# A change to a kernel

A Trainium2 kernel in Tile. Each change is traced through the code before it is run; then its result is given, and at the end why.

## The inputs

From the reference program:

~~~python
D_MODEL = 2048
BATCH = 1
SEQ = 256
DEPTH = 1
GRID_W = 64
HEAD_DIM = 128
N_Q_HEADS = 16
N_KV_HEADS = 4
Q_BLOCK = 128
ROPE_THETA = 10000.0
ROPE_AXIS_DIM = HEAD_DIM // 2
HGRN_HEADS = D_MODEL // 128
HGRN_EXPAND = 128
HGRN_HEAD_V = D_MODEL // HGRN_HEADS
HGRN_CHUNK = 64
D_FF = 4 * D_MODEL
PLE_DIM = 256
EPS = 1e-6
ATTN_Q = N_Q_HEADS * HEAD_DIM
ATTN_KV = N_KV_HEADS * HEAD_DIM
HGRN_K = HGRN_HEADS * HGRN_EXPAND
HGRN_V = HGRN_HEADS * HGRN_HEAD_V
IN_SPLITS = (ATTN_Q, ATTN_KV, ATTN_KV, HGRN_K, HGRN_K, HGRN_K, HGRN_V, HGRN_V, D_MODEL, D_MODEL)
D_IN = ATTN_Q + 2 * ATTN_KV + 3 * HGRN_K + 2 * HGRN_V + 2 * D_MODEL
kernel_name = "hybrid_gqa_axialrope_hgrn2_bidir_gated_merge"
_drawn_inputs = setup_inputs
def setup_inputs(seed: int = 0) -> dict:
    key = jax.random.key(seed)
    ks = jax.random.split(key, 20)
    f32 = jnp.float32
    nrm = lambda k, shape, scale: jax.random.normal(k, shape, f32) * scale
    gain = lambda k, shape: 1.0 + 0.05 * jax.random.normal(k, shape, f32)
    return {
        "x": jax.random.normal(ks[0], (BATCH, SEQ, D_MODEL), f32),
        "p": jax.random.normal(ks[1], (DEPTH, BATCH, SEQ, PLE_DIM), f32),
        "g_mix": gain(ks[2], (DEPTH, D_MODEL)),
        "w_in": nrm(ks[3], (DEPTH, D_MODEL, D_IN), D_MODEL ** -0.5),
        "g_q": gain(ks[4], (DEPTH, HEAD_DIM)),
        "g_k": gain(ks[5], (DEPTH, HEAD_DIM)),
        "w_o_attn": nrm(ks[6], (DEPTH, ATTN_Q, D_MODEL), ATTN_Q ** -0.5),
        "hgrn_lb": nrm(ks[7], (DEPTH + 1, 2, HGRN_K), 0.5),
        "g_hgrn": gain(ks[8], (DEPTH, HGRN_HEAD_V)),
        "w_o_hgrn": nrm(ks[9], (DEPTH, HGRN_V, D_MODEL), HGRN_V ** -0.5),
        "w_out": nrm(ks[10], (DEPTH, D_MODEL, D_MODEL), D_MODEL ** -0.5),
        "g_mlp": gain(ks[11], (DEPTH, D_MODEL)),
        "w_up": nrm(ks[12], (DEPTH, D_MODEL, D_FF), D_MODEL ** -0.5),
        "w_down": nrm(ks[13], (DEPTH, D_FF, D_MODEL), D_FF ** -0.5),
        "g_ple": gain(ks[14], (DEPTH, D_MODEL)),
        "w_ple_gate": nrm(ks[15], (DEPTH, D_MODEL, D_MODEL), D_MODEL ** -0.5),
        "w_ple": nrm(ks[16], (DEPTH, PLE_DIM, D_MODEL), PLE_DIM ** -0.5),
        "g_final": gain(ks[17], (D_MODEL,)),
    }
def setup_inputs(seed=0):
    import zlib
    import numpy as np
    out = dict(_drawn_inputs(seed))
    spreads = {}
    factors = {'g_q': 8.0, 'g_k': 8.0, 'hgrn_lb': 3.826, 'g_hgrn': 3.318, 'g_ple': 26.018}
    for name, (base, spread) in spreads.items():
        noise = np.random.default_rng([zlib.crc32(name.encode()), seed]).standard_normal(out[name].shape)
        drawn = base * np.exp(spread * noise) if base else spread * noise
        out[name] = __import__('jax').numpy.asarray(drawn.astype(out[name].dtype))
    for name, factor in factors.items():
        out[name] = (out[name] * factor).astype(out[name].dtype)
    return out
~~~

## The kernel

This version passes the check below.

~~~python
import numpy as np
import concourse.bass as bass
from concourse import mybir
F32 = mybir.dt.float32
F32R = mybir.dt.float32r
U8 = mybir.dt.uint8
AF = mybir.ActivationFunctionType
ALU = mybir.AluOpType
AX = mybir.AxisListType
PSUM = bass.MemoryType.PSUM
P = 128
D = 2048
S = 256
KT = D // P
NT = S // P
HD = 128
EPS = 1e-6
GROUPS = ["k", "v", "q0", "q1", "q2", "q3"] + [f"{c}{j}" for c in "igab" for j in range(4)]
LEVELS = (1, 2, 4, 8, 16, 32, 64)
MOV_AHEAD = 2
PREP_AHEAD = 1
def build(tc, xT, xtok, pT, gains, gfin_in, ropet, ident_in, masks_in, ghg_in, lb_in,
          w_mov, w_st, w_oa, w_oh, w_out, w_up, w_dn, w_pg, w_ple, out):
    nc = tc.nc
    act, dve, pool, pe, sp = nc.scalar, nc.vector, nc.gpsimd, nc.tensor, nc.sync
    def view(t, off, dims):
        return bass.AP(t.tensor, t.offset + off, [list(t.ap[0])] + [list(d) for d in dims])
    MLP = ("u0", "u1", "d0", "u2", "d1", "u3", "d2", "d3")
    order = []
    def plan(arr, n, j):
        order.extend((arr, j, c) for c in range(n))
    for g in GROUPS[:6]:
        plan("in", 4, GROUPS.index(g))
    for j in range(4):
        for g in "ig":
            plan("in", 4, GROUPS.index(f"{g}{j}"))
        for h in range(4 * j, 4 * j + 4):
            order.extend(("st", 3 * h + a) for a in range(3))
    for j in range(4):
        plan("in", 4, GROUPS.index(f"a{j}"))
        plan("oa", 4, j)
        plan("in", 4, GROUPS.index(f"b{j}"))
        plan("oh", 4, j)
    for j in range(4):
        plan("out", 4, j)
    for step in MLP:
        c = int(step[1])
        if step[0] == "u":
            order.extend(("up", 16 * c + f) for f in range(16))
        else:
            for j in range(4):
                plan("dn", 4, 4 * c + j)
    order += [("ple", 0), ("ple", 1)]
    for j in range(4):
        plan("pg", 4, j)
    aps = {"in": w_mov, "st": w_st, "oa": w_oa, "oh": w_oh, "out": w_out, "up": w_up, "dn": w_dn, "pg": w_pg,
           "ple": w_ple}
    import contextlib
    with contextlib.ExitStack() as es:
        def open_pool(name, bufs=1, **kw):
            st = contextlib.ExitStack()
            p = st.enter_context(tc.tile_pool(name=name, bufs=bufs, **kw))
            return p, st
        cst, st_ = open_pool("cst"); es.enter_context(st_)
        wraw, st_ = open_pool("wraw"); es.enter_context(st_)
        com, st_ = open_pool("com"); es.enter_context(st_)
        big, st_ = open_pool("big", 6); es.enter_context(st_)
        psg, st_ = open_pool("psg", 4, space=PSUM); es.enter_context(st_)
        psm, st_ = open_pool("psm", 4, space=PSUM); es.enter_context(st_)
        cnt = [0]
        def nm(s):
            cnt[0] += 1
            return f"{s}_{cnt[0]}"
        def bigt(dt, shape):
            return big.tile(shape, dt, tag="big", name=nm("big"))
        def gps():
            return psg.tile([P, 512], F32, tag="g", name=nm("g"))
        def mps():
            return psm.tile([P, 512], F32, tag="m", name=nm("m"))
        raws, preps = {}, {}
        pos = [0, 0, 0]
        def load(i):
            key = order[i]
            r = wraw.tile([P, 2048], F32, tag="raw", bufs=3, name=nm("raw"))
            src = aps[key[0]][key[1:]]
            if i == 0:
                sp.dma_start(r[:, :1024], src[:, :1024])
                sp.dma_start(r[:, 1024:], src[:, 1024:])
            else:
                sp.dma_start(r, src)
            raws[i] = r
        def prep(i):
            r = raws.pop(i)
            his, los = [], []
            for hf in range(2):
                sl = r[:, hf * 1024:(hf + 1) * 1024]
                hi = wraw.tile([P, 1024], F32R, tag="hi", bufs=4, name=nm("hi"))
                lo = wraw.tile([P, 1024], F32R, tag="lo", bufs=4, name=nm("lo"))
                act.activation(hi, sl, AF.Copy)
                dve.tensor_tensor(lo, sl, hi, ALU.subtract)
                his.append(hi)
                los.append(lo)
            preps[i] = (his, los)
        def next_w(key):
            i = pos[0]
            assert order[i] == key, (order[i], key)
            while pos[1] < min(len(order), i + 1 + MOV_AHEAD):
                load(pos[1]); pos[1] += 1
            while pos[2] < min(len(order), i + 1 + PREP_AHEAD):
                prep(pos[2]); pos[2] += 1
            pos[0] += 1
            return preps.pop(i)
        clock = [0.0]
        woven = []
        def weave(gen):
            woven.append([gen, 0.0])
        def advance(entry):
            try:
                entry[1] = clock[0] + next(entry[0])
            except StopIteration:
                woven.remove(entry)
        def tick(us):
            clock[0] += us
            for entry in list(woven):
                if clock[0] >= entry[1]:
                    advance(entry)
                    break
        def flush():
            while woven:
                advance(min(woven, key=lambda en: en[1]))
        def wsl(w, k, n):
            per = 1024 // n
            t = w[k // per]
            o = (k % per) * n
            return t[:, o:o + n]
        def xs(X, k):
            return X[k // 8][:, k % 8]
        def gemm_st(key, X, last=None):
            his, los = next_w(key)
            ps = gps()
            for k in range(KT):
                if k == 12 and last:
                    last()
                x = xs(X, k)
                pe.matmul(ps, wsl(his, k, P), x, start=k == 0, stop=False)
                pe.matmul(ps[:, :S], wsl(los, k, P), x[:, 0, :], start=False, stop=k == KT - 1)
                tick(0.327)
            return ps
        def merge(ps, z):
            act.activation(z, ps[:, S:], AF.Copy)
            dve.tensor_tensor(z, ps[:, :S], z, ALU.add)
            return z
        def gemm_mov(arr, j, X, last=None):
            ps = [gps() for _ in range(NT)]
            for c in range(4):
                if c == 3 and last:
                    last()
                his, los = next_w((arr, j, c))
                for a, ws in ((0, his), (1, his), (0, los)):
                    for kk in range(4):
                        k = 4 * c + kk
                        for t in range(NT):
                            pe.matmul(ps[t], xs(X, k)[:, a, t * P:(t + 1) * P], wsl(ws, kk, 512),
                                      start=k == 0 and a == 0 and ws is his, stop=k == KT - 1 and ws is los)
                        tick(0.433)
            return ps
        def proj(g, X):
            return gemm_mov("in", GROUPS.index(g), X)
        def to_T(srcs, X, e0, gain=None):
            yield 2.5
            for e in (e0, e0 + 2):
                tp = mps()
                for a in range(2):
                    for t in range(NT):
                        o = (e - e0 + a) * P
                        pe.transpose(tp[:, a * S + t * P:a * S + (t + 1) * P], srcs[t][:, o:o + P], ident)
                if gain is None:
                    dst = X[e // 8][:, e % 8:e % 8 + 2]
                    tv = tp.rearrange("p (e t) -> p e t", e=2)
                    act.activation(dst[:, :, 0, :], tv, AF.Copy)
                    dve.tensor_tensor(dst[:, :, 1, :], tv, dst[:, :, 0, :], ALU.subtract)
                else:
                    for a in range(2):
                        dst, tv, g = xs(X, e + a), tp[:, a * S:(a + 1) * S], gain[:, e + a:e + a + 1]
                        act.activation(dst[:, 0, :], tv, AF.Copy, scale=g)
                        dve.scalar_tensor_tensor(dst[:, 1, :], tv, g, dst[:, 0, :], ALU.mult, ALU.subtract)
                yield 0.5
        def ctile(shape, dt=F32):
            n = nm("c")
            return cst.tile(shape, dt, tag=n, name=n)
        ph1, st1 = open_pool("ph1", side="right")
        def t1(shape, tag, bufs=1, dt=F32):
            return ph1.tile(shape, dt, tag=tag, bufs=bufs, name=nm(tag))
        gn = ctile([P, 4, KT])
        ident = ctile([P, P])
        ones = ctile([P, 1])
        nhalf = ctile([P, 8])
        masks = ctile([P, len(LEVELS), P], U8)
        ghg = ctile([P, HD])
        lbt = ctile([P, 2, 2, KT])
        rp = t1([P, 2, 2 * NT, HD], "qT")
        mkf = t1([P, len(LEVELS), P], "pt")
        xf = bigt(F32, [P, KT, S])
        xg = bigt(F32, [P, KT, S])
        Hx = [bigt(F32R, [P, 8, 2, S]) for _ in range(2)]
        Hm = [bigt(F32R, [P, 8, 2, S]) for _ in range(2)]
        acc = t1([P, S], "acc")
        quarter = lambda X, qd: X[qd // 2][:, 4 * (qd % 2):4 * (qd % 2) + 4]
        def load_x(qd):
            sp.dma_start(xf[:, 4 * qd:4 * qd + 4], xT[:, 4 * qd:4 * qd + 4])
        def split(X, src, qd):
            hq = quarter(X, qd)
            act.activation(hq[:, :, 0, :], src, AF.Copy)
            dve.tensor_tensor(hq[:, :, 1, :], src, hq[:, :, 0, :], ALU.subtract)
        def scale_x(qd, eng):
            q4 = slice(4 * qd, 4 * qd + 4)
            eng.tensor_tensor(xg[:, q4], xf[:, q4], gn[:, 0, q4].unsqueeze(2).to_broadcast([P, 4, S]), ALU.mult)
            split(Hx, xg[:, q4], qd)
        dve.memset(ones, 1.0)
        dve.memset(nhalf, -0.5)
        sp.dma_start(gn, gains)
        load_x(0)
        load(0)
        load_x(1)
        load_x(2)
        load(1)
        load_x(3)
        pos[1] = 2
        scale_x(0, dve)
        prep(0)
        scale_x(1, dve)
        scale_x(2, pool)
        prep(1)
        scale_x(3, pool)
        pos[2] = 2
        def rsq(outt, v, n):
            pool.tensor_tensor(outt, v, nhalf[:, :n], ALU.pow)
        def token_r(acc, rt):
            ps = mps()
            for t in range(NT):
                pe.matmul(ps[:, t:t + 1], acc[:, t * P:(t + 1) * P], ones, start=True, stop=True)
            dve.tensor_scalar(rt, ps[:, :NT], 1.0 / D, EPS, ALU.mult, ALU.add)
            rsq(rt, rt, NT)
        def bcast_r(rt, R):
            ps = mps()
            for t in range(NT):
                pe.matmul(ps[:, t * P:(t + 1) * P], rt[:, t:t + 1].to_broadcast([P, P]), ident,
                          start=True, stop=True)
            dve.tensor_copy(R, ps[:, :S])
        rtok = ctile([P, NT])
        rtok_s = ctile([P, NT])
        R0 = t1([P, S], "R0")
        ropeg = t1([P, 2, 2, NT, HD], "ropeg")
        lmx = ctile([P, 2, KT])
        lex = ctile([P, 2, 2, KT])
        lsum = ctile([P, 2, KT])
        low = ctile([P, 2, KT])
        oml = ctile([P, 2, KT])
        def setup():
            for ap, src in ((ident, ident_in), (rp, ropet), (mkf, masks_in), (ghg, ghg_in), (lbt, lb_in)):
                sp.dma_start(ap, src)
            yield 5.0
            for qd in range(4):
                sq = xf[:, 4 * qd:4 * qd + 4]
                act.activation(sq, sq, AF.Square)
                pool.tensor_tensor(sq[:, 0:2], sq[:, 0:2], sq[:, 2:4], ALU.add)
                if qd == 0:
                    pool.tensor_tensor(acc, sq[:, 0], sq[:, 1], ALU.add)
                else:
                    pool.tensor_tensor(sq[:, 0], sq[:, 0], sq[:, 1], ALU.add)
                    pool.tensor_tensor(acc, acc, sq[:, 0], ALU.add)
                yield 2.0
            yield 4.0
            token_r(acc, rtok)
            dve.tensor_scalar(rtok_s, rtok, HD ** -0.5, None, ALU.mult)
            for w in (1, 0):
                for t in range(NT):
                    for a in range(2):
                        pool.tensor_tensor(ropeg[:, w, a, t], rp[:, 0, NT * a + t], rp[:, 1, 2 * w + a], ALU.mult)
            yield 8.0
            bcast_r(rtok, R0)
            dve.tensor_copy(masks, mkf)
            for qd in range(4):
                xq = xg[:, 4 * qd:4 * qd + 4]
                pool.tensor_tensor(xq, xq, R0.unsqueeze(1).to_broadcast([P, 4, S]), ALU.mult)
                split(Hm, xq, qd)
                yield 3.0
            dve.tensor_tensor(lmx, lbt[:, 0], lbt[:, 1], ALU.max)
            dve.tensor_tensor(lex, lbt, lmx.unsqueeze(1).to_broadcast([P, 2, 2, KT]), ALU.subtract)
            act.activation(lex, lex, AF.Exp)
            dve.tensor_tensor(lsum, lex[:, 0], lex[:, 1], ALU.add)
            dve.reciprocal(lsum, lsum)
            dve.tensor_tensor(low, lex[:, 0], lsum, ALU.mult)
            dve.tensor_tensor(oml, lex[:, 1], lsum, ALU.mult)
        def heads_T(ps, w, tag):
            zas = []
            for t in range(NT):
                ss = t1([P, 4], "ss", 2)
                scr = t1([P, HD], "scr", 2)
                for h in range(4):
                    act.activation(scr, ps[t][:, h * HD:(h + 1) * HD], AF.Square,
                                   scale=rtok_s[:, t:t + 1], accum_out=ss[:, h:h + 1])
                rs = t1([P, 4], "rs", 2)
                dve.tensor_scalar(rs, ss, EPS, None, ALU.add)
                rsq(rs, rs, 4)
                dve.tensor_scalar(rs, rs, rtok[:, t:t + 1], None, ALU.mult)
                zn = com.tile([P, 4, HD], F32, tag="ya", bufs=2, name=nm("zn"))
                for h in range(4):
                    act.activation(zn[:, h], ps[t][:, h * HD:(h + 1) * HD], AF.Copy, scale=rs[:, h:h + 1])
                za = t1([P, 4, HD], "za", 2)
                zb = t1([P, 4, HD], "zb", 1)
                cg = ropeg[:, w, 0, t].unsqueeze(1).to_broadcast([P, 4, HD])
                dve.tensor_tensor(za, zn, cg, ALU.mult)
                zs = view(zn, HD // 2, [[HD, 4], [-HD // 2, 2], [1, HD // 2]])
                sg = view(ropeg[:, w, 1, t], 0, [[0, 4], [HD // 2, 2], [1, HD // 2]])
                dve.tensor_tensor(zb.rearrange("p h (a b) -> p h a b", a=2), zs, sg, ALU.mult)
                dve.tensor_tensor(za, za, zb, ALU.add)
                zas.append(za)
            yield 6.0
            dstT = t1([P, 4, 2, S], tag, 1, F32R)
            for t in range(NT):
                tp = mps()
                for h in range(4):
                    pe.transpose(tp[:, h * P:(h + 1) * P], zas[t][:, h], ident)
                tv = tp.rearrange("p (h t) -> p h t", h=4)
                hi, lo = (dstT[:, :, a, t * P:(t + 1) * P] for a in range(2))
                act.activation(hi, tv, AF.Copy)
                dve.tensor_tensor(lo, tv, hi, ALU.subtract)
                yield 1.0
            return dstT
        kT = None
        def make_kT(ps):
            nonlocal kT
            kT = yield from heads_T(ps, 1, "kT")
        va = t1([P, NT, 2, 512], "va", 1, F32R)
        TERMS = ((0, 0), (1, 0), (0, 1))
        SC = HD ** -0.5
        def attend(j, ps):
            qT = yield from heads_T(ps, 0, "qT")
            probs, pts = {}, {}
            for i in range(6):
                if i < 4:
                    sc = mps()
                    for t in range(NT):
                        for n, (a, b) in enumerate(TERMS):
                            pe.matmul(sc[:, t * S:(t + 1) * S], qT[:, i, a, t * P:(t + 1) * P], kT[:, j, b],
                                      start=n == 0, stop=n == 2)
                    mx = t1([P, NT], "mx", 2)
                    dve.tensor_reduce(mx, sc.rearrange("p (t s) -> p t s", t=NT), AX.X, ALU.max)
                    dve.tensor_scalar(mx, mx, -SC, None, ALU.mult)
                    pr = com.tile([P, NT, S], F32, tag="yb", bufs=2, name=nm("pr"))
                    sm = t1([P, NT], "sm", 2)
                    for t in range(NT):
                        act.activation(pr[:, t], sc[:, t * S:(t + 1) * S], AF.Exp, bias=mx[:, t:t + 1], scale=SC,
                                       accum_out=sm[:, t:t + 1])
                    dve.reciprocal(sm, sm)
                    for t in range(NT):
                        dve.tensor_scalar(pr[:, t], pr[:, t], sm[:, t:t + 1], None, ALU.mult)
                    probs[i] = pr
                    yield 1.0
                if 0 <= i - 2 < 4:
                    pt = pts.pop(i - 2)
                    av = mps()
                    for s in range(NT):
                        for n, (a, b) in enumerate(TERMS):
                            pe.matmul(av[:, :S], va[:, s, a, j * HD:(j + 1) * HD], pt[:, s, b],
                                      start=s == n == 0, stop=s == NT - 1 and n == 2)
                    o = xs(OA, 4 * j + i - 2)
                    act.activation(o[:, 0, :], av[:, :S], AF.Copy)
                    dve.tensor_tensor(o[:, 1, :], av[:, :S], o[:, 0, :], ALU.subtract)
                    yield 1.0
                if 0 <= i - 1 < 4:
                    pr = probs.pop(i - 1)
                    tp = mps()
                    for s in range(NT):
                        for t in range(NT):
                            pe.transpose(tp[:, s * S + t * P:s * S + (t + 1) * P], pr[:, t, s * P:(s + 1) * P], ident)
                    pt = t1([P, NT, 2, S], "pt", 1, F32R)
                    tv = tp.rearrange("p (s t) -> p s t", s=NT)
                    act.activation(pt[:, :, 0], tv, AF.Copy)
                    dve.tensor_tensor(pt[:, :, 1], tv, pt[:, :, 0], ALU.subtract)
                    pts[i - 1] = pt
                yield 3.0
        weave(setup())
        ps = proj("k", Hx)
        weave(make_kT(ps))
        ps = proj("v", Hx)
        for t in range(NT):
            act.activation(va[:, t, 0], ps[t], AF.Copy, scale=rtok[:, t:t + 1])
            dve.scalar_tensor_tensor(va[:, t, 1], ps[t], rtok[:, t:t + 1], va[:, t, 0], ALU.mult, ALU.subtract)
        OA = [bigt(F32R, [P, 8, 2, S]) for _ in range(2)]
        for j in range(4):
            weave(attend(j, proj(f"q{j}", Hx)))
        ps_i0 = proj("i0", Hm)
        flush()
        st1.close()
        ph2, st2 = open_pool("ph2", side="right")
        def t2(shape, tag, bufs=2, dt=F32):
            return ph2.tile(shape, dt, tag=tag, bufs=bufs, name=nm(tag))
        OH = [bigt(F32R, [P, 8, 2, S]) for _ in range(2)]
        def scan_head(h, q, T, vi, gg):
            hh = h % 4
            KK = t2([P, 2, S], "KK")
            dve.tensor_scalar(KK, T, -1.0, 1.0, ALU.mult, ALU.add)
            KS = t2([P, S], "KS", 1)
            pool.tensor_tensor(KS, KK[:, 0], KK[:, 1], ALU.add)
            QQ = t2([P, 2, S], "QQ")
            dve.tensor_tensor(QQ, q.unsqueeze(1).to_broadcast([P, 2, S]), view(T, S, [[-S, 2], [1, S]]), ALU.mult)
            SD = t2([P, NT, P], "SD")
            tiles = lambda ap: ap[:, :S].rearrange("p (t s) -> p t s", t=NT)
            def merged(t, off, L, n):
                return view(t, off, [[2 * L, n], [S + L, 2], [1, L]])
            def keys(L):
                kc = t2([P, S], "kc")
                act.activation(kc.rearrange("p (n a b) -> p n a b", a=2, b=L), merged(KK, 0, L, S // (2 * L)), AF.Copy)
                return kc
            kc = keys(1)
            yield 4.5
            for li, L in enumerate(LEVELS):
                pl = mps()
                for t in range(NT):
                    pe.matmul(pl[:, t * P:(t + 1) * P], kc[:, t * P:(t + 1) * P], merged(QQ, t * P, L, P // (2 * L)),
                              start=True, stop=True)
                nb = S // L
                kv, qv = merged(KK, 0, L, nb // 2), merged(QQ, 0, L, nb // 2)
                dve.tensor_tensor(kv, kv, view(T, 1, [[2, nb // 2], [nb - 1, 2], [0, L]]), ALU.mult)
                if L < 64:
                    kc = keys(2 * L)
                dve.tensor_tensor(qv, qv, view(T, nb + 1, [[2, nb // 2], [-(nb + 1), 2], [0, L]]), ALU.mult)
                if li == 0:
                    act.activation(SD, tiles(pl), AF.Copy)
                else:
                    dve.copy_predicated(SD, masks[:, li].unsqueeze(1).to_broadcast([P, NT, P]), tiles(pl))
                if L < 64:
                    Tn = t2([P, 2, nb // 2], f"T{2 * L}", 1)
                    pool.tensor_tensor(Tn, view(T, 0, [[nb, 2], [2, nb // 2]]),
                                       view(T, 1, [[nb, 2], [2, nb // 2]]), ALU.mult)
                    T = Tn
                yield 3.0 if L == 1 else 2.0
            pd = mps()
            for t in range(NT):
                pe.matmul(pd[:, t * P:(t + 1) * P], KS[:, t * P:(t + 1) * P], q[:, t * P:(t + 1) * P],
                          start=True, stop=True)
            dve.copy_predicated(SD, masks[:, 0].unsqueeze(1).to_broadcast([P, NT, P]), tiles(pd))
            yield 1.0
            px = mps()
            pe.matmul(px[:, P:2 * P], KK[:, 0, 0:P], QQ[:, 1, P:2 * P], start=True, stop=True)
            pe.matmul(px[:, 0:P], KK[:, 1, P:2 * P], QQ[:, 0, 0:P], start=True, stop=True)
            SX = t2([P, NT, P], "SX", 1)
            act.activation(SX, tiles(px), AF.Copy)
            yield 1.5
            po = mps()
            for t in range(NT):
                ov = po[:, t * P:(t + 1) * P]
                pe.matmul(ov, SD[:, t], vi[:, t, hh * P:(hh + 1) * P], start=True, stop=False)
                pe.matmul(ov, SX[:, t], vi[:, 1 - t, hh * P:(hh + 1) * P], start=False, stop=True)
            ss = t2([P, NT], "ss")
            og = t2([P, NT, P], "og", 1)
            for t in range(NT):
                act.activation(og[:, t], po[:, t * P:(t + 1) * P], AF.Square, scale=HD ** -0.5,
                               accum_out=ss[:, t:t + 1])
            dve.tensor_scalar(ss, ss, EPS, None, ALU.add)
            rsq(ss, ss, NT)
            for t in range(NT):
                dve.scalar_tensor_tensor(og[:, t], po[:, t * P:(t + 1) * P], ss[:, t:t + 1],
                                         gg[:, t, hh * P:(hh + 1) * P], ALU.mult, ALU.mult)
            yield 5.0
            tp = mps()
            for t in range(NT):
                pe.transpose(tp[:, t * P:(t + 1) * P], og[:, t], ident)
            o = xs(OH, h)
            act.activation(o[:, 0, :], tp[:, :S], AF.Copy)
            dve.tensor_tensor(o[:, 1, :], tp[:, :S], o[:, 0, :], ALU.subtract)
        for j in range(4):
            ps = proj(f"i{j}", Hm) if j else ps_i0
            vi = t2([P, NT, 512], "vi")
            for t in range(NT):
                act.activation(vi[:, t], ps[t], AF.Copy)
            ps = proj(f"g{j}", Hm)
            gg = t2([P, NT, 512], "gg")
            for t in range(NT):
                act.activation(gg[:, t], ps[t], AF.Sigmoid)
                dve.tensor_tensor(gg[:, t], ps[t], gg[:, t], ALU.mult)
                g4 = gg[:, t].rearrange("p (h v) -> p h v", h=4)
                pool.tensor_tensor(g4, g4, ghg.unsqueeze(1).to_broadcast([P, 4, HD]), ALU.mult)
            for h in range(4 * j, 4 * j + 4):
                ps = gemm_st(("st", 3 * h), Hm)
                q = t2([P, S], "q")
                sg = t2([P, S], "sg")
                merge(ps, q)
                act.activation(sg, q, AF.Sigmoid)
                dve.tensor_tensor(q, q, sg, ALU.mult)
                T = t2([P, 2, S], "T1")
                for d in range(2):
                    ps = gemm_st(("st", 3 * h + 1 + d), Hm)
                    merge(ps, T[:, d])
                    act.activation(T[:, d], T[:, d], AF.Sigmoid)
                    dve.tensor_scalar(T[:, d], T[:, d], oml[:, d, h:h + 1], low[:, d, h:h + 1], ALU.mult, ALU.add)
                weave(scan_head(h, q, T, vi, gg))
        ctok = lambda tag: [com.tile([P, 512], F32, tag=tag, bufs=2, name=nm(tag)) for _ in range(NT)]
        MX = None
        for j in range(4):
            ya, yb = ctok("ya"), ctok("yb")
            ps = proj(f"a{j}", Hm)
            for t in range(NT):
                act.activation(ya[t], ps[t], AF.Sigmoid)
            ps = gemm_mov("oa", j, OA)
            for t in range(NT):
                dve.tensor_tensor(ya[t], ps[t], ya[t], ALU.mult)
            ps = proj(f"b{j}", Hm)
            for t in range(NT):
                act.activation(yb[t], ps[t], AF.Sigmoid)
            if j == 0:
                flush()
                st2.close()
                ph3, st3 = open_pool("ph3", side="right")
                MX = [ph3.tile([P, 8, 2, S], F32R, tag=f"MX{i}", name=nm("MX")) for i in range(2)]
            ps = gemm_mov("oh", j, OH)
            for t in range(NT):
                dve.tensor_tensor(yb[t], ps[t], yb[t], ALU.mult)
                dve.tensor_tensor(ya[t], ya[t], yb[t], ALU.add)
            weave(to_T(ya, MX, 4 * j))
        xr = bigt(F32, [P, NT, D])
        for t in range(NT):
            sp.dma_start(xr[:, t], xtok[t])
        H1 = [bigt(F32R, [P, 8, 2, S]) for _ in range(2)]
        rows = lambda j: [xr[:, t, 512 * j:512 * j + 512] for t in range(NT)]
        sums = [ctile([P, NT, 4]) for _ in range(3)]
        rr = [ctile([P, NT]) for _ in range(3)]
        def squares(i, j, t):
            act.activation(junk(), rows(j)[t], AF.Square, accum_out=sums[i][:, t, j:j + 1])
        def row_r(i):
            dve.tensor_reduce(rr[i], sums[i], AX.X, ALU.add)
            dve.tensor_scalar(rr[i], rr[i], 1.0 / D, EPS, ALU.mult, ALU.add)
            rsq(rr[i], rr[i], NT)
        junk = lambda: com.tile([P, 512], F32, tag="yb", bufs=2, name=nm("junk"))
        for j in range(4):
            ps = gemm_mov("out", j, MX, last=flush)
            for t in range(NT):
                dve.tensor_tensor(rows(j)[t], ps[t], rows(j)[t], ALU.add)
                squares(0, j, t)
            weave(to_T(rows(j), H1, 4 * j, gn[:, 1]))
        UA = UB = Hp = t4 = None
        r1s = ctile([P, NT])
        for step in MLP:
            c = int(step[1])
            if step[0] == "u":
                for f in range(16):
                    ps = gemm_st(("up", c * 16 + f), H1, last=flush if c == f == 0 else None)
                    if c == f == 0:
                        st3.close()
                        ph4, st4 = open_pool("ph4", side="right")
                        def t4(shape, tag, bufs=2, dt=F32):
                            return ph4.tile(shape, dt, tag=tag, bufs=bufs, name=nm(tag))
                        row_r(0)
                        dve.tensor_tensor(r1s, rr[0], rr[0], ALU.mult)
                        UA = [bigt(F32R, [P, 8, 2, S]) for _ in range(2)]
                        UB = [t4([P, 8, 2, S], f"UB{i}", 1, F32R) for i in range(2)]
                    r = merge(ps, t4([P, S], "r"))
                    uu = t4([P, S], "uu")
                    dve.scalar_tensor_tensor(uu, r, 0.0, r, ALU.max, ALU.mult)
                    u = xs(UA if c % 2 == 0 else UB, f)
                    act.activation(u[:, 0, :], uu, AF.Copy)
                    dve.tensor_tensor(u[:, 1, :], uu, u[:, 0, :], ALU.subtract)
                continue
            if c == 3:
                Hp = [bigt(F32R, [P, 8, 2, S]) for _ in range(2)]
            for j in range(4):
                ps = gemm_mov("dn", 4 * c + j, UA if c % 2 == 0 else UB)
                for t in range(NT):
                    xj = rows(j)[t]
                    dve.scalar_tensor_tensor(xj, ps[t], r1s[:, t:t + 1], xj, ALU.mult, ALU.add)
                    if c == 3:
                        squares(1, j, t)
                if c == 3:
                    weave(to_T(rows(j), Hp, 4 * j, gn[:, 2]))
        pH = bigt(F32R, [P, 2, 2, S])
        pf = com.tile([P, 2, S], F32, tag="ya", bufs=2, name=nm("pf"))
        gfin = bigt(F32, [P, D])
        sp.dma_start(pf, pT)
        sp.dma_start(gfin, gfin_in)
        act.activation(pH[:, :, 0, :], pf, AF.Copy)
        dve.tensor_tensor(pH[:, :, 1, :], pf, pH[:, :, 0, :], ALU.subtract)
        PP = bigt(F32, [P, NT, D])
        for c in range(2):
            his, los = next_w(("ple", c))
            for j in (2 * c, 2 * c + 1):
                ps = [gps() for _ in range(NT)]
                for a, ws in ((0, his), (1, his), (0, los)):
                    for k in range(2):
                        for t in range(NT):
                            pe.matmul(ps[t], pH[:, k, a, t * P:(t + 1) * P], wsl(ws, 2 * (j % 2) + k, 512),
                                      start=k == 0 and a == 0 and ws is his, stop=k == 1 and ws is los)
                        tick(0.433)
                for t in range(NT):
                    act.activation(PP[:, t, 512 * j:512 * j + 512], ps[t], AF.Copy)
        row_r(1)
        for j in range(4):
            ps = gemm_mov("pg", j, Hp, last=flush)
            for t in range(NT):
                z = com.tile([P, 512], F32, tag="ya", bufs=2, name=nm("z"))
                xj = rows(j)[t]
                act.activation(z, ps[t], AF.Sigmoid, scale=rr[1][:, t:t + 1])
                dve.tensor_tensor(z, z, PP[:, t, 512 * j:512 * j + 512], ALU.mult)
                dve.tensor_tensor(xj, xj, z, ALU.add)
                squares(2, j, t)
                if j < 3:
                    pool.tensor_tensor(xj, xj, gfin[:, 512 * j:512 * j + 512], ALU.mult)
        row_r(2)
        for j in range(4):
            for t in range(NT):
                xj, r = rows(j)[t], rr[2][:, t:t + 1]
                if j == 3:
                    dve.scalar_tensor_tensor(xj, xj, r, gfin[:, 512 * j:512 * j + 512], ALU.mult, ALU.mult)
                elif t == 0:
                    dve.tensor_scalar(xj, xj, r, None, ALU.mult)
                else:
                    act.activation(xj, xj, AF.Copy, scale=r)
                sp.dma_start(out[t][:, 512 * j:512 * j + 512], xj)
        st4.close()
def _stationary(w, n):
    return np.ascontiguousarray(w.reshape(KT, P, n, P).transpose(2, 1, 0, 3).reshape(n, P, D))
def _moving(w):
    return np.ascontiguousarray(w.reshape(4, 4, P, -1, 512).transpose(3, 0, 2, 1, 4).reshape(-1, 4, P, D))
def _feat(v):
    return np.moveaxis(v.reshape(v.shape[:-1] + (KT, P)), -1, 0)
def kernel(x, p, g_mix, w_in, g_q, g_k, w_o_attn, hgrn_lb, g_hgrn, w_o_hgrn, w_out,
           g_mlp, w_up, w_down, g_ple, w_ple_gate, w_ple, g_final):
    import concourse.bacc as bacc
    import concourse.tile as tile
    from concourse.bass_utils import run_bass_kernel_spmd
    A = lambda a: np.asarray(a)
    x, p, w_in = A(x)[0], A(p)[0, 0], A(w_in)[0]
    perm = np.concatenate([np.r_[0:32], np.r_[64:96], np.r_[32:64], np.r_[96:128]])
    o = 0
    cols = {}
    for name, n in (("q", 2048), ("k", 512), ("v", 512), ("qr", 2048), ("ff", 2048), ("fb", 2048),
                    ("i", 2048), ("g", 2048), ("ga", 2048), ("gr", 2048)):
        cols[name] = w_in[:, o:o + n]
        o += n
    def hperm(w):
        return w.reshape(D, -1, HD)[:, :, perm].reshape(D, -1)
    cols["q"], cols["k"] = hperm(cols["q"]), hperm(cols["k"])
    w_mov = np.concatenate([_moving(cols[c]) for c in ("k", "v", "q", "i", "g", "ga", "gr")])
    sq, sf, sb = (_stationary(cols[c], 16) for c in ("qr", "ff", "fb"))
    w_st = np.stack([sq, sf, sb], 1).reshape(48, P, D)
    w_dn = _moving(A(w_down)[0].reshape(4, D, D).transpose(1, 0, 2).reshape(D, 4 * D))
    w_pl = np.ascontiguousarray(A(w_ple)[0].reshape(2, P, 2, 2, 512).transpose(2, 1, 3, 0, 4).reshape(2, P, D))
    gains = np.stack([_feat(A(g)) for g in (A(g_mix)[0], A(g_mlp)[0], A(g_ple)[0], A(g_final))], 1)
    t = np.arange(S)
    inv = (10000.0 ** (-np.arange(0, 64, 2, dtype=np.float32) / 64)).astype(np.float32)
    ar = (t // 64).astype(np.float32)[:, None] * inv
    ac = (t % 64).astype(np.float32)[:, None] * inv
    ang = np.concatenate([ar, ac], 1).astype(np.float32)
    cos = np.concatenate([np.cos(ang), np.cos(ang)], 1)
    sin = np.concatenate([-np.sin(ang), np.sin(ang)], 1)
    tok = lambda a: a.reshape(NT, P, HD).transpose(1, 0, 2)
    rope = np.zeros((P, 2, 2 * NT, HD), np.float32)
    rope[:, 0, :NT], rope[:, 0, NT:] = tok(cos), tok(sin)
    for w, g in enumerate((A(g_q)[0], A(g_k)[0])):
        rope[:, 1, 2 * w] = g[perm][None]
        rope[:, 1, 2 * w + 1] = np.roll(g[perm], HD // 2)[None]
    ii = np.arange(P)
    masks = np.stack([ii[:, None] == ii[None]] +
                     [(ii[:, None] // (2 * L) == ii[None] // (2 * L)) & (ii[:, None] // L != ii[None] // L)
                      for L in LEVELS[1:]], 1).astype(np.float32)
    feed = {
        "xT": np.ascontiguousarray(x.reshape(S, KT, P).transpose(2, 1, 0)),
        "xtok": np.ascontiguousarray(x.reshape(NT, P, D)),
        "pT": np.ascontiguousarray(p.reshape(S, 2, P).transpose(2, 1, 0)),
        "gains": np.ascontiguousarray(gains),
        "gfin_in": np.ascontiguousarray(np.broadcast_to(A(g_final)[None], (P, D))),
        "ropet": rope,
        "ident_in": np.eye(P, dtype=np.float32),
        "masks_in": masks,
        "ghg_in": np.ascontiguousarray(np.broadcast_to(A(g_hgrn)[0][None], (P, HD))),
        "lb_in": np.ascontiguousarray(_feat(A(hgrn_lb))),
        "w_mov": w_mov,
        "w_st": w_st,
        "w_oa": _moving(A(w_o_attn)[0]),
        "w_oh": _moving(A(w_o_hgrn)[0]),
        "w_out": _moving(A(w_out)[0]),
        "w_up": _stationary(A(w_up)[0], 64),
        "w_dn": w_dn,
        "w_pg": _moving(A(w_ple_gate)[0]),
        "w_ple": w_pl,
    }
    nc = bacc.Bacc("TRN2", target_bir_lowering=False, num_devices=1)
    args = [nc.dram_tensor(n, a.shape, mybir.dt.from_np(a.dtype), kind="ExternalInput").ap() for n, a in feed.items()]
    out = nc.dram_tensor("out_x", (NT, P, D), F32, kind="ExternalOutput").ap()
    with tile.TileContext(nc) as tc:
        build(tc, *args, out)
    r = run_bass_kernel_spmd(nc, [feed], core_ids=[0])
    return np.asarray(r.results[0]["out_x"]).reshape(1, S, D)
~~~

## The check

Each version is built for the chip and then run in the instruction-level simulator with its race detector on. The run must end, and the outputs must be finite and agree with the reference within bounds. A version can fail by a data race, a semaphore race, a deadlock, NaN or inf, wrong values, a read of memory that it has not written, or a refusal by the build. The simulator fills memory that was never written with NaN and refuses most reads of bytes that still belong to an earlier tile. Tile gives a tile its slot at its first write; tiles of one tag take their slots in the order in which the code first writes them, while other ready work may be reordered; a deadlock over slots is found when the kernel is built.

## Change 1, to the kernel above

~~~diff
--- before.py
+++ after.py
@@ -83,24 +83,21 @@
             key = order[i]
             r = wraw.tile([P, 2048], F32, tag="raw", bufs=3, name=nm("raw"))
             src = aps[key[0]][key[1:]]
-            if i == 0:
-                sp.dma_start(r[:, :1024], src[:, :1024])
-                sp.dma_start(r[:, 1024:], src[:, 1024:])
-            else:
-                sp.dma_start(r, src)
+            sp.dma_start(r, src)
             raws[i] = r
+        def prep_half(i, hf):
+            sl = raws[i][:, hf * 1024:(hf + 1) * 1024]
+            hi = wraw.tile([P, 1024], F32R, tag="hi", bufs=4, name=nm("hi"))
+            lo = wraw.tile([P, 1024], F32R, tag="lo", bufs=4, name=nm("lo"))
+            act.activation(hi, sl, AF.Copy)
+            dve.tensor_tensor(lo, sl, hi, ALU.subtract)
+            his, los = preps.setdefault(i, ([], []))
+            his.append(hi)
+            los.append(lo)
         def prep(i):
-            r = raws.pop(i)
-            his, los = [], []
             for hf in range(2):
-                sl = r[:, hf * 1024:(hf + 1) * 1024]
-                hi = wraw.tile([P, 1024], F32R, tag="hi", bufs=4, name=nm("hi"))
-                lo = wraw.tile([P, 1024], F32R, tag="lo", bufs=4, name=nm("lo"))
-                act.activation(hi, sl, AF.Copy)
-                dve.tensor_tensor(lo, sl, hi, ALU.subtract)
-                his.append(hi)
-                los.append(lo)
-            preps[i] = (his, los)
+                prep_half(i, hf)
+            del raws[i]
         def next_w(key):
             i = pos[0]
             assert order[i] == key, (order[i], key)
@@ -111,6 +108,7 @@
             pos[0] += 1
             return preps.pop(i)
         clock = [0.0]
+        last_mm = [None]
         woven = []
         def weave(gen):
             woven.append([gen, 0.0])
@@ -121,7 +119,7 @@
                 woven.remove(entry)
         def tick(us):
             clock[0] += us
-            for entry in list(woven):
+            for entry in woven[:2]:
                 if clock[0] >= entry[1]:
                     advance(entry)
                     break
@@ -150,19 +148,20 @@
             act.activation(z, ps[:, S:], AF.Copy)
             dve.tensor_tensor(z, ps[:, :S], z, ALU.add)
             return z
-        def gemm_mov(arr, j, X, last=None):
+        def gemm_mov(arr, j, X, last=None, stagger=False):
             ps = [gps() for _ in range(NT)]
             for c in range(4):
                 if c == 3 and last:
                     last()
                 his, los = next_w((arr, j, c))
-                for a, ws in ((0, his), (1, his), (0, los)):
-                    for kk in range(4):
-                        k = 4 * c + kk
-                        for t in range(NT):
-                            pe.matmul(ps[t], xs(X, k)[:, a, t * P:(t + 1) * P], wsl(ws, kk, 512),
-                                      start=k == 0 and a == 0 and ws is his, stop=k == KT - 1 and ws is los)
-                        tick(0.433)
+                for ts in ((0,), (1,)) if stagger and c == 3 else (range(NT),):
+                    for a, ws in ((0, his), (1, his), (0, los)):
+                        for kk in range(4):
+                            k = 4 * c + kk
+                            for t in ts:
+                                last_mm[0] = pe.matmul(ps[t], xs(X, k)[:, a, t * P:(t + 1) * P], wsl(ws, kk, 512),
+                                          start=k == 0 and a == 0 and ws is his, stop=k == KT - 1 and ws is los)
+                            tick(0.216 * len(ts))
             return ps
         def proj(g, X):
             return gemm_mov("in", GROUPS.index(g), X)
@@ -193,7 +192,6 @@
             return ph1.tile(shape, dt, tag=tag, bufs=bufs, name=nm(tag))
         gn = ctile([P, 4, KT])
         ident = ctile([P, P])
-        ones = ctile([P, 1])
         nhalf = ctile([P, 8])
         masks = ctile([P, len(LEVELS), P], U8)
         ghg = ctile([P, HD])
@@ -203,31 +201,36 @@
         xf = bigt(F32, [P, KT, S])
         xg = bigt(F32, [P, KT, S])
         Hx = [bigt(F32R, [P, 8, 2, S]) for _ in range(2)]
-        Hm = [bigt(F32R, [P, 8, 2, S]) for _ in range(2)]
-        acc = t1([P, S], "acc")
+        Hm = []
         quarter = lambda X, qd: X[qd // 2][:, 4 * (qd % 2):4 * (qd % 2) + 4]
         def load_x(qd):
             sp.dma_start(xf[:, 4 * qd:4 * qd + 4], xT[:, 4 * qd:4 * qd + 4])
-        def split(X, src, qd):
-            hq = quarter(X, qd)
+        def split(X, src, qd, part=slice(0, 4)):
+            hq = quarter(X, qd)[:, part]
             act.activation(hq[:, :, 0, :], src, AF.Copy)
             dve.tensor_tensor(hq[:, :, 1, :], src, hq[:, :, 0, :], ALU.subtract)
         def scale_x(qd, eng):
             q4 = slice(4 * qd, 4 * qd + 4)
             eng.tensor_tensor(xg[:, q4], xf[:, q4], gn[:, 0, q4].unsqueeze(2).to_broadcast([P, 4, S]), ALU.mult)
             split(Hx, xg[:, q4], qd)
-        dve.memset(ones, 1.0)
         dve.memset(nhalf, -0.5)
         sp.dma_start(gn, gains)
-        load_x(0)
-        load(0)
+        raws[0] = wraw.tile([P, 2048], F32, tag="raw", bufs=3, name=nm("raw"))
+        for a in range(2):
+            k2, w2 = slice(2 * a, 2 * a + 2), slice(1024 * a, 1024 * a + 1024)
+            sp.dma_start(xf[:, k2], xT[:, k2])
+            sp.dma_start(raws[0][:, w2], w_mov[order[0][1:]][:, w2])
         load_x(1)
+        load(1)
         load_x(2)
-        load(1)
+        load(2)
         load_x(3)
-        pos[1] = 2
-        scale_x(0, dve)
-        prep(0)
+        pos[1] = 3
+        for a in range(2):
+            k2 = slice(2 * a, 2 * a + 2)
+            dve.tensor_tensor(xg[:, k2], xf[:, k2], gn[:, 0, k2].unsqueeze(2).to_broadcast([P, 2, S]), ALU.mult)
+            split(Hx, xg[:, k2], 0, k2)
+            prep_half(0, a)
         scale_x(1, dve)
         scale_x(2, pool)
         prep(1)
@@ -235,12 +238,6 @@
         pos[2] = 2
         def rsq(outt, v, n):
             pool.tensor_tensor(outt, v, nhalf[:, :n], ALU.pow)
-        def token_r(acc, rt):
-            ps = mps()
-            for t in range(NT):
-                pe.matmul(ps[:, t:t + 1], acc[:, t * P:(t + 1) * P], ones, start=True, stop=True)
-            dve.tensor_scalar(rt, ps[:, :NT], 1.0 / D, EPS, ALU.mult, ALU.add)
-            rsq(rt, rt, NT)
         def bcast_r(rt, R):
             ps = mps()
             for t in range(NT):
@@ -249,6 +246,7 @@
             dve.tensor_copy(R, ps[:, :S])
         rtok = ctile([P, NT])
         rtok_s = ctile([P, NT])
+        xss = ctile([P, NT, 2])
         R0 = t1([P, S], "R0")
         ropeg = t1([P, 2, 2, NT, HD], "ropeg")
         lmx = ctile([P, 2, KT])
@@ -256,30 +254,33 @@
         lsum = ctile([P, 2, KT])
         low = ctile([P, 2, KT])
         oml = ctile([P, 2, KT])
+        have_r = []
         def setup():
             for ap, src in ((ident, ident_in), (rp, ropet), (mkf, masks_in), (ghg, ghg_in), (lbt, lb_in)):
                 sp.dma_start(ap, src)
-            yield 5.0
-            for qd in range(4):
-                sq = xf[:, 4 * qd:4 * qd + 4]
-                act.activation(sq, sq, AF.Square)
-                pool.tensor_tensor(sq[:, 0:2], sq[:, 0:2], sq[:, 2:4], ALU.add)
-                if qd == 0:
-                    pool.tensor_tensor(acc, sq[:, 0], sq[:, 1], ALU.add)
-                else:
-                    pool.tensor_tensor(sq[:, 0], sq[:, 0], sq[:, 1], ALU.add)
-                    pool.tensor_tensor(acc, acc, sq[:, 0], ALU.add)
-                yield 2.0
-            yield 4.0
-            token_r(acc, rtok)
+            yield 12.0
+            xt = bigt(F32, [P, NT, D])
+            for t in range(NT):
+                for a in range(2):
+                    with tc.issue_after(last_mm[0].ins):
+                        xh = xt[:, t, 1024 * a:1024 * a + 1024]
+                        sp.dma_start(xh, xtok[t][:, 1024 * a:1024 * a + 1024])
+                        act.activation(xh, xh, AF.Square, accum_out=xss[:, t, a:a + 1])
+                    yield 2.6
+            dve.tensor_tensor(rtok, xss[:, :, 0], xss[:, :, 1], ALU.add)
+            dve.tensor_scalar(rtok, rtok, 1.0 / D, EPS, ALU.mult, ALU.add)
+            rsq(rtok, rtok, NT)
             dve.tensor_scalar(rtok_s, rtok, HD ** -0.5, None, ALU.mult)
             for w in (1, 0):
                 for t in range(NT):
                     for a in range(2):
                         pool.tensor_tensor(ropeg[:, w, a, t], rp[:, 0, NT * a + t], rp[:, 1, 2 * w + a], ALU.mult)
-            yield 8.0
-            bcast_r(rtok, R0)
+            have_r.append(True)
+            yield 20.0
+            with tc.issue_after(last_mm[0].ins):
+                bcast_r(rtok, R0)
             dve.tensor_copy(masks, mkf)
+            Hm.extend(bigt(F32R, [P, 8, 2, S]) for _ in range(2))
             for qd in range(4):
                 xq = xg[:, 4 * qd:4 * qd + 4]
                 pool.tensor_tensor(xq, xq, R0.unsqueeze(1).to_broadcast([P, 4, S]), ALU.mult)
@@ -292,7 +293,7 @@
             dve.reciprocal(lsum, lsum)
             dve.tensor_tensor(low, lex[:, 0], lsum, ALU.mult)
             dve.tensor_tensor(oml, lex[:, 1], lsum, ALU.mult)
-        def heads_T(ps, w, tag):
+        def heads_T(ps, w, tag, pause):
             zas = []
             for t in range(NT):
                 ss = t1([P, 4], "ss", 2)
@@ -316,7 +317,7 @@
                 dve.tensor_tensor(zb.rearrange("p h (a b) -> p h a b", a=2), zs, sg, ALU.mult)
                 dve.tensor_tensor(za, za, zb, ALU.add)
                 zas.append(za)
-            yield 6.0
+            yield pause
             dstT = t1([P, 4, 2, S], tag, 1, F32R)
             for t in range(NT):
                 tp = mps()
@@ -326,17 +327,19 @@
                 hi, lo = (dstT[:, :, a, t * P:(t + 1) * P] for a in range(2))
                 act.activation(hi, tv, AF.Copy)
                 dve.tensor_tensor(lo, tv, hi, ALU.subtract)
-                yield 1.0
+                yield 2.0 if t == 0 else 3.0
             return dstT
         kT = None
         def make_kT(ps):
             nonlocal kT
-            kT = yield from heads_T(ps, 1, "kT")
+            while not have_r:
+                yield 0.5
+            kT = yield from heads_T(ps, 1, "kT", 18.0)
         va = t1([P, NT, 2, 512], "va", 1, F32R)
         TERMS = ((0, 0), (1, 0), (0, 1))
         SC = HD ** -0.5
         def attend(j, ps):
-            qT = yield from heads_T(ps, 0, "qT")
+            qT = yield from heads_T(ps, 0, "qT", 7.0)
             probs, pts = {}, {}
             for i in range(6):
                 if i < 4:
@@ -357,7 +360,7 @@
                     for t in range(NT):
                         dve.tensor_scalar(pr[:, t], pr[:, t], sm[:, t:t + 1], None, ALU.mult)
                     probs[i] = pr
-                    yield 1.0
+                    yield 1.5
                 if 0 <= i - 2 < 4:
                     pt = pts.pop(i - 2)
                     av = mps()
@@ -368,7 +371,7 @@
                     o = xs(OA, 4 * j + i - 2)
                     act.activation(o[:, 0, :], av[:, :S], AF.Copy)
                     dve.tensor_tensor(o[:, 1, :], av[:, :S], o[:, 0, :], ALU.subtract)
-                    yield 1.0
+                    yield 1.5
                 if 0 <= i - 1 < 4:
                     pr = probs.pop(i - 1)
                     tp = mps()
@@ -385,6 +388,7 @@
         ps = proj("k", Hx)
         weave(make_kT(ps))
         ps = proj("v", Hx)
+        assert have_r
         for t in range(NT):
             act.activation(va[:, t, 0], ps[t], AF.Copy, scale=rtok[:, t:t + 1])
             dve.scalar_tensor_tensor(va[:, t, 1], ps[t], rtok[:, t:t + 1], va[:, t, 0], ALU.mult, ALU.subtract)
@@ -415,7 +419,7 @@
                 act.activation(kc.rearrange("p (n a b) -> p n a b", a=2, b=L), merged(KK, 0, L, S // (2 * L)), AF.Copy)
                 return kc
             kc = keys(1)
-            yield 4.5
+            yield 5.0
             for li, L in enumerate(LEVELS):
                 pl = mps()
                 for t in range(NT):
@@ -436,19 +440,19 @@
                     pool.tensor_tensor(Tn, view(T, 0, [[nb, 2], [2, nb // 2]]),
                                        view(T, 1, [[nb, 2], [2, nb // 2]]), ALU.mult)
                     T = Tn
-                yield 3.0 if L == 1 else 2.0
-            pd = mps()
-            for t in range(NT):
-                pe.matmul(pd[:, t * P:(t + 1) * P], KS[:, t * P:(t + 1) * P], q[:, t * P:(t + 1) * P],
-                          start=True, stop=True)
-            dve.copy_predicated(SD, masks[:, 0].unsqueeze(1).to_broadcast([P, NT, P]), tiles(pd))
-            yield 1.0
+                if L == 2:
+                    pd = mps()
+                    for t in range(NT):
+                        pe.matmul(pd[:, t * P:(t + 1) * P], KS[:, t * P:(t + 1) * P], q[:, t * P:(t + 1) * P],
+                                  start=True, stop=True)
+                    dve.copy_predicated(SD, masks[:, 0].unsqueeze(1).to_broadcast([P, NT, P]), tiles(pd))
+                yield 3.5 if L == 1 else 2.0
             px = mps()
             pe.matmul(px[:, P:2 * P], KK[:, 0, 0:P], QQ[:, 1, P:2 * P], start=True, stop=True)
             pe.matmul(px[:, 0:P], KK[:, 1, P:2 * P], QQ[:, 0, 0:P], start=True, stop=True)
             SX = t2([P, NT, P], "SX", 1)
             act.activation(SX, tiles(px), AF.Copy)
-            yield 1.5
+            yield 2.0
             po = mps()
             for t in range(NT):
                 ov = po[:, t * P:(t + 1) * P]
@@ -464,7 +468,7 @@
             for t in range(NT):
                 dve.scalar_tensor_tensor(og[:, t], po[:, t * P:(t + 1) * P], ss[:, t:t + 1],
                                          gg[:, t, hh * P:(hh + 1) * P], ALU.mult, ALU.mult)
-            yield 5.0
+            yield 4.0
             tp = mps()
             for t in range(NT):
                 pe.transpose(tp[:, t * P:(t + 1) * P], og[:, t], ident)
@@ -596,7 +600,7 @@
                     act.activation(PP[:, t, 512 * j:512 * j + 512], ps[t], AF.Copy)
         row_r(1)
         for j in range(4):
-            ps = gemm_mov("pg", j, Hp, last=flush)
+            ps = gemm_mov("pg", j, Hp, last=flush, stagger=j == 3)
             for t in range(NT):
                 z = com.tile([P, 512], F32, tag="ya", bufs=2, name=nm("z"))
                 xj = rows(j)[t]
~~~

### Trace

1. Hunks in order.
- `load`/`prep`: the two-piece first load leaves `load`; `prep_half` fills tags `hi`/`lo` (4 slots each) by halves; `del raws[i]` replaces `pop`.
- `last_mm`, and `tick` scanning `woven[:2]`.
- `gemm_mov`: `stagger` option, `ts` loop, tick 0.216 per matmul.
- `ones`, `acc`, `token_r` removed; `Hm` starts empty; `split` takes `part`.
- Start-up: halves of chunk 0 and of the first quarter of `xf`; loads 0 to 2; `pos[1] = 3`.
- `xss`, `have_r`; `setup` takes sums of squares from token-major `xt` (tag `big`, 6 slots) and allocates `Hm` there.
- `heads_T` pauses, `make_kT` poll, `attend` yields.
- `scan_head`: diagonal block `pd` moves to `L == 2`; yields change.
- `pg` with `stagger=j == 3`.

2. Start-up bookkeeping. `order[0]` is `("in", 0, 0)`, so `w_mov[order[0][1:]]` is `w_mov[0, 0]`, a [128, 2048] slab. `w2` is 0:1024 then 1024:2048, so both halves of `raws[0]` are written before `prep_half(0, a)` reads each. `preps.setdefault(0, ...)` ends with two hi and two lo tiles. At the first `next_w`, `pos[1]` is 3 and the bound is 0+1+2 = 3; `pos[2]` is 2 and the bound is 2: nothing repeats. The next call loads chunk 3 and preps chunk 2. `raws[0]` is never deleted; does that pin a raw slot? A release depends on a tile's accessors, and `xf` likewise stays named while its `big` slot must be reused. Not pinned.

3. Halved scaling. `k2` is 0:2 then 2:4; `quarter(Hx, 0)` is `Hx[0][:, 0:4]`, and `[:, part]` selects [128, 2, 2, 256] against a source of [128, 2, 256]. Every element of `Hx[0][:, 0:4]` is written once. In `setup` the default part covers all four. The shapes agree.

4. Slots of `big`. First writes run `xf`, `xg`, `Hx0`, `Hx1`, `xt`, `Hm0`, `Hm1`, `OA0`, `OA1`. The first six fit. `Hm1` needs a released slot: `xf` is last read by `scale_x(3, pool)`, since the in-place squares on it are gone, and `xt` is last read by the four Squares. `OA0` takes the other. `OA1` can take `xg`, whose last read is the fourth `split(Hm, ...)`. After that live tiles are Hx, Hm, OA: six, as `OH` expects when Hx dies after q3. No cycle.

5. Norm values. `xt[:, t, ...]` is loaded from `xtok[t]`, tokens on partitions. `accum_out=xss[:, t, a:a+1]` fills four columns, all before `dve.tensor_tensor(rtok, xss[:, :, 0], xss[:, :, 1], ALU.add)`. Then 1/D, EPS and the power -0.5, as `token_r` did on raw x. Same quantity, same layout. Neither `ones` nor `acc` has another reader.

6. Timing of `setup`, tick 0.432, 48 ticks a projection. Tick 1 issues the constant loads; the pieces of `xt` come at ticks 29, 36, 43, 50; `rtok` and `have_r` at 57; `bcast_r` and `Hm.extend` at 104; quarters at 104, 111, 118, 125; the end at 132. `assert have_r` runs after tick 96. `proj("i0", Hm)` begins at tick 288, so the list is full. `last_mm[0]` is set before the first tick by the matmuls ahead of it.

7. `issue_after`. The edge applies only to instructions on the named instruction's engine, here TensorE. The DMA and Square blocks thus gain no edge; their real dependencies (DMA write, then Square, then sum) remain tracked. The `bcast_r` matmuls follow a q0 matmul. Does a q0 matmul wait on them? q0 needs the k banks released, which `heads_T` does with `rtok`, not `R0`. No cycle. The `yield`s stand outside the `with`.

8. `make_kT` polls from tick 49, passes `have_r` at 58, and reads both k banks there. psg has four slots: k and v hold them, and q0 starts at tick 97, after the readers in code. kT finishes near tick 112; the first attention scores are at tick 174. `rp` (tag `qT`) is last read at 57 and `mkf` (tag `pt`) at 104, both before their successors are written at 162 and 189.

9. Does `woven[:2]` starve an attention generator holding q banks? `attend(0)` starts at 145 and ends at 248. `attend(1)` starts at 193, ends 297. `attend(2)` is woven at 240, third in line, and starts at 250, so q2's banks are read before i0 at 288. `attend(3)` starts at 298; i0 has q2's slots, and q3's are freed there. Nothing waits on unreleased banks.

10. Single-slot `qT`: `attend(1)` first writes it at tick 210, yet `attend(0)` reads its own for `i == 3` scores at tick 211. Is that a slot deadlock? The write waits for those score matmuls. They need `kT`, the old `qT` and a psm slot. The four earlier psm tiles are sc2, av0, tp1 and the new tp; only the new tp is held by the blocked activation, and sc2's readers come before it. The proj matmuls between use weights prepped at chunk start. So the scores proceed, even with each engine kept in code order, and `qT` is released. The same holds for attends 2 and 3 (315 against 317).

11. `pt` and `pr`. `attend(0)` reads pt3 at 237, `attend(1)` writes pt0 at 238; `pr` has two slots and the oldest is always read first (230 before 234). At the flush after tick 336, `attend(3)` may write its pt0 before `attend(2)`'s final av is traced: both then have due time clock+3, and `min` picks the earlier entry, `attend(2)`. That av needs only a free psm slot and pt3, so the wait ends.

12. Moved `pd`. `KS` sums KK before any level scales it, and `q` is unchanged by the levels. SD is wholly written at `li == 0`, and `pd` follows the predicated copy of `li == 1`. Could later masks overwrite the diagonal? They require `ii // L` to differ, false on the diagonal. `masks[:, 0]` is the diagonal. The result is the same, and q is released sooner.

13. Scan occupancy. Rounded yields give about 29.4 against two heads every 31.4, so a third head finds a place in `woven[:2]`; KK, QQ, SD with two slots and SX, og, T levels with one are spaced by about 15.7. The later `flush` precedes `st2.close()` and the first use of OH.

14. `stagger`. In chunk 3 all terms for t=0, then t=1, go to separate banks. `start` needs k == 0, impossible there; `stop` needs k == 15 with `los`, met once per bank. Each product is added once. PSUM rules in the Trainium skill make `first_mm` matter only per bank and quadrant, so the order is harmless.

15. Space: `acc` leaves ph1 (1 KiB), `ones` leaves and `xss` of 16 bytes enters; `xt` uses an existing slot. No growth.

16. Weighing: no fault was found. The riskiest new access is `attend(1)` writing `qT` one tick before the last reads of the old tile; it closes with the score matmuls being independent of the blocked write. Residual risk lies in the build's slot scheduling. The forecast is a pass.

Verdict before the run: it passes the check (chance of passing: 83 in 100).

### Result

The version passed the check.

## Why change 1 passed

A near version read memory that it had not written, or went out of bounds:

~~~text
RuntimeError: Attempt to read data for sbuf tensor c_25_134 (id: 30) accessed memory that's uninitialized
~~~

From that version to this one:

~~~diff
--- before.py
+++ after.py
@@ -255,4 +255,5 @@
         low = ctile([P, 2, KT])
         oml = ctile([P, 2, KT])
+        have_r = []
         def setup():
             for ap, src in ((ident, ident_in), (rp, ropet), (mkf, masks_in), (ghg, ghg_in), (lbt, lb_in)):
@@ -275,4 +276,5 @@
                     for a in range(2):
                         pool.tensor_tensor(ropeg[:, w, a, t], rp[:, 0, NT * a + t], rp[:, 1, 2 * w + a], ALU.mult)
+            have_r.append(True)
             yield 20.0
             with tc.issue_after(last_mm[0].ins):
@@ -331,4 +333,6 @@
         def make_kT(ps):
             nonlocal kT
+            while not have_r:
+                yield 0.5
             kT = yield from heads_T(ps, 1, "kT", 18.0)
         va = t1([P, NT, 2, 512], "va", 1, F32R)
@@ -385,4 +389,5 @@
         weave(make_kT(ps))
         ps = proj("v", Hx)
+        assert have_r
         for t in range(NT):
             act.activation(va[:, t, 0], ps[t], AF.Copy, scale=rtok[:, t:t + 1])
~~~

The easiest break is `rtok_s`. `setup()` now writes it only after four pieces of `xt`, and `heads_T` reads it in `scale=rtok_s[:, t:t + 1]`. Program order comes from `tick`. At 0.432 per tick, `setup()` traces the pieces at ticks 29, 36, 43 and 50 and writes `rtok`, `rtok_s` and `ropeg` at 57. `make_kT` is woven after tick 48 and is due at 49, while `setup()` is not due until 50.

Here `while not have_r: yield 0.5` makes it poll at 49, 51, 53 and 55 and go on at 58, after `have_r.append(True)`. `assert have_r` does not wait: it only checks, while the code is traced, that `rtok` was written before the `va` reads of it.

The near version lacks these lines, so at tick 49 the Square on the k banks is traced before any write of `rtok_s`. Tile's dependencies follow traced accesses, so no later write can be ordered ahead of that read. Counting `nm` calls, `rtok` gets `c_24` and `rtok_s` gets `c_25`, the name in the message; its suffix is not explained by the code.

In the old kernel, shorter yields put `token_r` and `rtok_s` at tick 43, before 49, so timing alone protected the read. The deciding rule, that unwritten memory may as a rule not be read, comes from the stated check and the message; the order comes from the code.

The trace in hindsight. The forecast was right. Steps 6 and 8 decided it: `have_r` at tick 57, polling from 49, passage at 58; all three recount. The trace did not say that an unguarded `make_kT` would run at 49, before the write, but its numbers show it. Recounts of `qT` (210 against 211, 315 against 317) and `pt` (237 against 238) agree. Step 2's guess that the undeleted `raws[0]` pins no slot, and the reliance on Tile's slot scheduling in steps 4, 10 and 11, are settled by the build and simulator run; nothing here was run on a chip.

To carry over. When a change moves a producer later inside interleaved generators, recount the tick at which its write is traced and the earliest tick at which each consumer can be resumed. Where the consumer can come first, look for an explicit guard such as `have_r`.
